# A change to a kernel

A Trainium2 kernel in Tile for eight cores. Each change is traced through the code before it is run; then its result is given, and at the end why.

## The inputs

From the reference program:

~~~python
D_MODEL = 2048
BATCH = 1
SEQ = 256
DEPTH = 1
POOL_WINDOWS = (2, 4, 8, 16)
POOL_GROUPS = 4
POOL_WIDTH = D_MODEL // 2
POOL_GROUP_DIM = POOL_WIDTH // POOL_GROUPS
GLA_HEADS = 4
GLA_KEY_DIM = D_MODEL // 2
GLA_VALUE_DIM = D_MODEL
GLA_HEAD_K = GLA_KEY_DIM // GLA_HEADS
GLA_HEAD_V = GLA_VALUE_DIM // GLA_HEADS
GLA_GATE_RANK = 16
GLA_GATE_TAU = 16.0
GLA_CHUNK = 64
D_FF = -(-8 * D_MODEL // (3 * 256)) * 256
N_BRANCHES = 2
EPS = 1e-6
IN_SIZES = (POOL_WIDTH, GLA_KEY_DIM, GLA_KEY_DIM, GLA_VALUE_DIM, GLA_GATE_RANK, GLA_VALUE_DIM, N_BRANCHES * D_MODEL)
D_IN = sum(IN_SIZES)
kernel_name = "hybrid_pool_gla_gated_block"
_drawn_inputs = setup_float32
def setup_float32(seed: int = 0) -> dict:
    key = jax.random.key(0)
    ks = jax.random.split(key, 20)
    f32 = jnp.float32
    L = DEPTH
    def nrm(k, shape, fan_in):
        return jax.random.normal(k, shape, f32) * (fan_in ** -0.5)
    def gain(k, shape):
        return 1.0 + 0.05 * jax.random.normal(k, shape, f32)
    return {
        "x": jax.random.normal(ks[0], (BATCH, SEQ, D_MODEL), f32),
        "norm_mix_pre": gain(ks[1], (L, D_MODEL)),
        "w_in": nrm(ks[2], (L, D_MODEL, D_IN), D_MODEL),
        "w_gate_up": nrm(ks[3], (L, GLA_GATE_RANK, GLA_KEY_DIM), GLA_GATE_RANK),
        "b_gate": 0.1 * jax.random.normal(ks[4], (L, GLA_KEY_DIM), f32),
        "w_pool": nrm(ks[5], (L, POOL_GROUPS, POOL_GROUP_DIM, POOL_GROUP_DIM), POOL_GROUP_DIM),
        "pool_scale": gain(ks[6], (L, POOL_WIDTH)),
        "gla_norm": gain(ks[7], (L, GLA_HEAD_V)),
        "w_branch_a": nrm(ks[8], (L, POOL_WIDTH, D_MODEL), POOL_WIDTH),
        "w_branch_b": nrm(ks[9], (L, GLA_VALUE_DIM, D_MODEL), GLA_VALUE_DIM),
        "b_branch_gates": 0.01 * jax.random.normal(ks[10], (L, N_BRANCHES, D_MODEL), f32),
        "w_out": nrm(ks[11], (L, D_MODEL, D_MODEL), D_MODEL),
        "norm_mix_post": gain(ks[12], (L, D_MODEL)),
        "norm_ffn_pre": gain(ks[13], (L, D_MODEL)),
        "w_ffn_gate": nrm(ks[14], (L, D_MODEL, D_FF), D_MODEL),
        "w_ffn_up": nrm(ks[15], (L, D_MODEL, D_FF), D_MODEL),
        "w_ffn_down": nrm(ks[16], (L, D_FF, D_MODEL), D_FF),
        "norm_ffn_post": gain(ks[17], (L, D_MODEL)),
    }
def setup_float32(seed=0):
    import zlib
    import numpy as np
    out = dict(_drawn_inputs(seed))
    spreads = {}
    factors = {'b_gate': 2.943, 'b_branch_gates': 8.0}
    for name, (base, spread) in spreads.items():
        noise = np.random.default_rng([zlib.crc32(name.encode()), seed]).standard_normal(out[name].shape)
        drawn = base * np.exp(spread * noise) if base else spread * noise
        out[name] = __import__('jax').numpy.asarray(drawn.astype(out[name].dtype))
    for name, factor in factors.items():
        out[name] = (out[name] * factor).astype(out[name].dtype)
    return out
def setup_inputs():
    return {k: jnp.asarray(v).astype(jnp.bfloat16) for k, v in setup_float32(0).items()}
~~~

## The kernel

This version passes the check below. Lines that stand in the diff are not repeated here, as marked.

~~~python
import numpy as np
import concourse.bass as bass
from concourse import mybir
C8 = ("core_a", "core_b", "hbm")
F32 = mybir.dt.float32
BF = mybir.dt.bfloat16
I32 = mybir.dt.int32
U8 = mybir.dt.uint8
A = mybir.AluOpType
ACT = mybir.ActivationFunctionType
GROUPS = [list(range(8))]
EPS = 1e-6
D = 2048
P = 128
WINS = (2, 4, 8, 16)
SIZES = (64, 32, 16, 8, 4, 2, 1)
def input_shard_spec():
    return {
        "w_gate_up": (None, None, C8),
        "b_gate": (None, C8),
        "w_pool": (None, ("core_a", "core_b"), None, "hbm"),
        "pool_scale": (None, C8),
        "gla_norm": (None, "hbm"),
        "w_branch_a": (None, None, C8),
        "w_branch_b": (None, None, C8),
        "b_branch_gates": (None, None, C8),
        "w_out": (None, C8, None),
        "w_ffn_gate": (None, None, C8),
        "w_ffn_up": (None, None, C8),
        "w_ffn_down": (None, C8, None),
    }
def _consts():
    import ml_dtypes
    bf = ml_dtypes.bfloat16
    t = np.arange(P)
    cm = np.zeros((P, 9, P), np.float32)
    mk = np.zeros((P, 8, P), np.uint8)
    for l, s in enumerate(SIZES):
        for i in range(P):
            r = (i // (2 * s)) * 2 * s + s - 1
            if i > r:
                cm[r + 1 : i + 1, l, i] = 1
                mk[r - s + 1 : r + 1, l, i] = 1
            else:
                cm[i + 1 : r + 1, l, i] = 1
    cm[:, 7, :] = t[:, None] > t[None, :]
    cm[:, 8, :] = t[:, None] <= t[None, :]
    mk[:, 7, :] = np.eye(P)
    cm /= 16.0
    pool = np.zeros((8, P, 384), np.float32)
    for c in range(8):
        w = WINS[c // 2]
        full = np.zeros((256, 256), np.float32)
        for i in range(256):
            lo = max(i + 1 - w, 0)
            full[lo : i + 1, i] = 1.0 / (i + 1 - lo)
            full[i, i] -= 1.0
        pool[c, :, :256] = full[:128]
        pool[c, :, 256:] = full[128:, 128:]
    b8 = (t[:, None] // 8 == t[None, :] // 8).astype(np.float32)
    ident = np.eye(P, dtype=np.float32)
    return (
        cm.reshape(P, 9 * P).astype(bf),
        mk.reshape(P, 8 * P),
        pool.reshape(8 * P, 384).astype(bf),
        b8,
        ident,
        ident.astype(bf),
    )
def kernel(tc, ins, outs):
    nc = tc.nc
    cm_np, mk_np, pool_np, b8_np, idf_np, idb_np = _consts()
    cm_d = nc.inline_tensor(cm_np, "c_levels")
    mk_d = nc.inline_tensor(mk_np, "c_masks")
    pl_d = nc.inline_tensor(pool_np, "c_pool")
    b8_d = nc.inline_tensor(b8_np, "c_grp")
    idf_d = nc.inline_tensor(idf_np, "c_idf")
    idb_d = nc.inline_tensor(idb_np, "c_idb")
    x = ins["x"][0]
    w_in = ins["w_in"][0]
    out = outs[0][0]
    from contextlib import ExitStack
    with ExitStack() as st:
        sb = st.enter_context(tc.sbuf_pool(name="sb", bufs=1))
        ps = st.enter_context(tc.psum_pool(name="ps", bufs=8))
        def bank(dt=F32):
            return ps.tile([P, 512 if dt == F32 else 1024], dt, tag="b", name="bank")
        cnt = [0]
        def sbt(shape, dt=BF, name=None, **kw):
            cnt[0] += 1
            size = int(np.prod(shape[1:])) * (4 if dt in (F32, I32) else 2)
# ... lines 92 to 98 stand in the diff
            nc.vector.tensor_scalar(v[:], ssq, inv_n, EPS, A.mult, A.add)
            nc.vector.tensor_scalar(
                t[:].bitcast(I32), v[:].bitcast(I32), 1, -1, A.logical_shift_right, A.bitwise_xor
            )
            nc.vector.tensor_tensor(y[:].bitcast(I32), t[:].bitcast(I32), magic[:, 0:n], A.add)
            for it in range(3):
                nc.vector.tensor_tensor(t[:], y[:], y[:], A.mult)
# ... lines 106 to 223 stand in the diff
            for a in range(0, 16, 4):
                pt = bank(BF)
                for j in range(4):
                    nc.tensor.transpose(
                        pt[:, j * P : (j + 1) * P], x_sb[h][:, (a + j) * P : (a + j + 1) * P], idb[:]
                    )
                nc.vector.tensor_tensor(
                    hT[:, a : a + 4, h * P : (h + 1) * P],
                    pt[:, 0:512].rearrange("p (a t) -> p a t", a=4),
                    gpf[:, a : a + 4].unsqueeze(2).broadcast_to([P, 4, P]),
                    A.mult,
# ... lines 235 to 242 stand in the diff
        Rb = sbt([P, 256], F32, "Rb")
        nc.vector.tensor_copy(Rb[:], rb_ps[:, 0:256])
        def natural(w, n, h, dst_bank, off=0):
            for k in range(16):
                nc.tensor.matmul(
                    dst_bank[:, off : off + n], hT[:, k, h * P : (h + 1) * P], w[:, k, :],
                    start=(k == 0), stop=(k == 15),
                )
        def tform(w, lo, m, dst_bank, off=0):
            for k in range(16):
                lh = w[:, k, lo : lo + m]
                nc.tensor.matmul(dst_bank[0:m, off : off + 256], lh, hT[:, k, :], start=(k == 0), stop=(k == 15))
        V = sbt([P, 2, 256], BF, "V")
        for h in range(2):
            b = bank()
            natural(wv, 256, h, b)
            nc.scalar.activation(V[:, h, :], b[:, 0:256], ACT.Copy, scale=rx[:, h : h + 1])
        glrT = sbt([33, 256], BF, "glrT")
        nc.gpsimd.memset(glrT[:], 0.0)
        nc.gpsimd.memset(glrT[32:33, :], 1.0)
        b = bank()
        for k in range(16):
            nc.tensor.matmul(b[0:16, 0:256], wglr[:, k // 2, k % 2, :], hT[:, k, :], start=(k == 0), stop=(k == 15))
        nc.vector.tensor_tensor(glrT[0:16, :], b[0:16, 0:256], Rb[0:16, :], A.mult)
        qT = sbt([P, 256], BF, "qT")
        b = bank()
        tform(wqk, 0, P, b)
        nc.vector.scalar_tensor_tensor(qT[:], b[:, 0:256], 1.0 / 16.0, Rb[:], A.mult, A.mult)
        kT = sbt([P, 256], BF, "kT")
        b = bank()
        tform(wqk, P, P, b)
        nc.vector.tensor_tensor(kT[:], b[:, 0:256], Rb[:], A.mult)
        zb = bank()
        for h in range(2):
            nc.tensor.matmul(zb[:, h * P : (h + 1) * P], glrT[:, h * P : (h + 1) * P], wgu[:], start=True, stop=True)
        za = sbt([P, 256], F32, "za")
        nc.scalar.activation(za[:], zb[:, 0:256], ACT.Abs)
        nc.scalar.activation(za[:], za[:], ACT.Exp, scale=-1.0)
        nc.scalar.activation(za[:], za[:], ACT.Ln, bias=1.0)
        la = sbt([P, 256], F32, "la")
# ... lines 283 to 333 stand in the diff
            b = bank()
            natural(wp, P, h, b)
            nc.scalar.activation(pn[:, h, :], b[:, 0:P], ACT.Copy, scale=rx[:, h : h + 1])
        b = bank()
        nc.tensor.matmul(b[:, 0:256], pn[:, 0, :], plm[:, 0:256], start=True, stop=False)
# ... lines 339 to 350 stand in the diff
        for vb in range(2):
# ... lines 352 to 366 stand in the diff
        nc.vector.tensor_copy(psf[:], pscale[:])
        o2 = sbt([P, 2, 2, P], BF, "o2")
        for h in range(2):
            tk = slice(h * P, (h + 1) * P)
            b = bank()
            for vb in range(2):
                vs = slice(vb * P, (vb + 1) * P)
                if h == 0:
                    nc.tensor.matmul(b[:, vs], V[:, 0, vs], AT[:, 0:P], start=True, stop=True)
                else:
                    nc.tensor.matmul(b[:, vs], V[:, 0, vs], AT[:, 256:384], start=True, stop=False)
                    nc.tensor.matmul(b[:, vs], V[:, 1, vs], AT[:, P:256], start=False, stop=True)
            nc.scalar.activation(o2[:, h, :, :], b[:, 0:256].rearrange("p (a t) -> p a t", a=2), ACT.Square)
            for vb in range(2):
                nc.vector.scalar_tensor_tensor(
                    pay2[h][:, vb * P : (vb + 1) * P], b[:, vb * P : (vb + 1) * P], gnf[:, vb : vb + 1],
                    sr[:, vb, tk], A.mult, A.mult,
                )
# ... lines 385 to 391 stand in the diff
            b = bank()
            for vb in range(2):
# ... lines 394 to 400 stand in the diff
            ssq = sbt([P, 4], F32)
            sv = ev2[h][:, :, 384:386].rearrange("p (a z) o -> p a z o", z=2)
            nc.vector.tensor_reduce(ssq[:], sv, mybir.AxisListType.XY, A.add)
            rh = sbt([P, 4], F32)
            rsqrt(rh[:], ssq[:], 1.0 / 512, 4)
            ba = bank()
# ... lines 407 to 413 stand in the diff
                    bb = bank()
                off = (hd % 2) * 256
                for q in range(4):
                    R, vb = 2 * hd + q // 2, q % 2
                    nc.tensor.matmul(
                        bb[:, off : off + 256], ev2[h][:, R, vb * P : (vb + 1) * P], wb[:, 2 * R + vb, :],
                        start=(q == 0), stop=(q == 3),
                    )
                if hd == 0:
                    nc.vector.tensor_scalar(yb[:], bb[:, off : off + 256], rh[:, 0:1], None, A.mult)
                else:
# ... lines 425 to 438 stand in the diff
                    nc.tensor.matmul(
                        b[:, :], mT[:, kb * P : (kb + 1) * P], wo[:, kb, c * 512 : (c + 1) * 512],
                        start=(kb == 0), stop=(kb == 1),
                    )
                if c % 2 == 0:
# ... lines 444 to 474 stand in the diff
            for j in range(2):
                nc.tensor.transpose(pt[:, j * P : (j + 1) * P], h2[:, j * P : (j + 1) * P], idb[:])
# ... lines 477 to 499 stand in the diff
                    mw = P if j < 5 else 64
                    nc.tensor.matmul(
                        b[:, :], aT[0:mw, j, :], wd[j][0:mw, c * 512 : (c + 1) * 512],
                        start=(j == 0), stop=(j == 5),
                    )
                if c % 2 == 0:
# ... lines 506 to 523 stand in the diff
~~~

## The check

Each version is built for the chip and then run in the instruction-level simulator with its race detector on. The run must end, and the outputs must be finite and agree with the reference within bounds. A version can fail by a data race, a semaphore race, a deadlock, NaN or inf, wrong values, a read of memory that it has not written, or a refusal by the build. The simulator fills memory that was never written with NaN and refuses most reads of bytes that still belong to an earlier tile. Tile gives a tile its slot at its first write; tiles of one tag take their slots in the order in which the code first writes them, while other ready work may be reordered; a deadlock over slots is found when the kernel is built. The race detector takes semaphore waits and drains, with what follows from them, as order. Queue order serves between TensorE's matmuls and transposes, except in the row-tile case below; on another engine it does not order a compute instruction's write after an earlier compute instruction's read, whatever the distance. It also counts as data races, when nothing orders them, two engines on one PSUM bank and 32-partition quadrant, reads included; two matmuls from different row tiles of one tiling mode into one bank and quadrant; and two Pool instructions in which different Q7 cores both read or both write the same 16 partitions, the cores being counted from each operand's start partition. A wait on an engine's compute instruction covers its earlier compute instructions. Most reads of SBUF or PSUM bytes last written under another tensor's name are refused, padding included.

## Change 1, to the kernel above

~~~diff
--- before.py
+++ after.py
@@ -92,7 +92,18 @@
             if name is None and size >= 256:
                 kw = {"tag": f"r{size}", "bufs": 6}
             return sb.tile(shape, dt, name=name or f"t{cnt[0]}", **kw)
+        def after(inst, *others, sync=True):
+            kind = mybir.DependencyClass.Sync if sync else mybir.DependencyClass.NoSync
+            for o in others:
+                tc.add_manual_dep(
+                    inst.ins, o.ins.name,
+                    mybir.DependencyInfo(kind, mybir.DependencyReason.DATA), reason="order",
+                )
         def rsqrt(dst, ssq, inv_n, n):
+            t = sbt([P, n], F32)
+            nc.scalar.activation(t[:], ssq, ACT.Ln, scale=inv_n, bias=epst[:])
+            return nc.scalar.activation(dst, t[:], ACT.Exp, scale=-0.5)
+        def newton(dst, ssq, inv_n, n):
             v = sbt([P, n], F32)
             y = sbt([P, n], F32)
             t = sbt([P, n], F32)
@@ -106,118 +117,134 @@
                 nc.vector.tensor_tensor(t[:], t[:], v[:], A.mult)
                 nc.vector.tensor_scalar(t[:], t[:], -0.5, 1.5, A.mult, A.add)
                 nc.vector.tensor_tensor(dst if it == 2 else y[:], y[:], t[:], A.mult)
-        def exchange(dst, src, pattern, mode, sizes=None):
-            with tc.collective(replica_groups=GROUPS, shared_outs=[dst], sems=1) as cc:
+        def exchange(dst, src, pattern, mode, sizes=None, stream=None):
+            with tc.collective(
+                replica_groups=GROUPS, shared_outs=[dst], sems=1, stream=stream
+            ) as cc:
                 (recv,) = cc.sems
                 inc = cc.remote_dma_broadcast_einops(
                     dst, src, remote_sem=recv, sizes=sizes, **{mode: pattern}
                 )
                 cc.wait_inc(recv, inc, acquire=[dst])
+            return cc.last_trigger
+        queue = []
+        def ld(out_, in_, dep=None, depth=4):
+            d = nc.sync.dma_start(out=out_, in_=in_, allow_slow_non_contiguous=True)
+            if len(queue) >= depth:
+                after(d, queue[-depth])
+            if dep is not None:
+                after(d, dep)
+            queue.append(d)
+            return d
         pid = nc.sync.partition_id()
-        pidg = nc.gpsimd.partition_id()
         pidv = nc.vector.partition_id()
+        idb = sbt([P, P], BF, "idb")
+        nc.scalar.dma_start(out=idb[:], in_=idb_d[:, :])
         x_sb = [sbt([P, D], BF, f"x{h}", tag="xs", bufs=2) for h in range(2)]
         for h in range(2):
             nc.scalar.dma_start(out=x_sb[h][:], in_=x[h * P : (h + 1) * P, :])
         glr_own = sbt([P, 2, 16], BF, "glr_own")
-        nc.gpsimd.dma_start(
-            out=glr_own[:],
-            in_=w_in[bass.ds(pidg * 256, 256), 5120:5136].rearrange("(a p) c -> p a c", p=P),
-        )
-        idb = sbt([P, P], BF, "idb")
-        nc.scalar.dma_start(out=idb[:], in_=idb_d[:, :])
+        ld(glr_own[:], w_in[bass.ds(pid * 256, 256), 5120:5136].rearrange("(a p) c -> p a c", p=P))
+        gprow = sbt([16, P], BF, "gprow")
+        nc.scalar.dma_start(out=gprow[:], in_=ins["norm_mix_pre"][0].rearrange("(a p) -> a p", p=P))
+        def wcol(base, n, tile_, lo, step=4, dep=None):
+            for a in range(0, 16, step):
+                ld(
+                    tile_[:, a : a + step, lo : lo + n],
+                    w_in[a * P : (a + step) * P, bass.ds(base + pid * n, n)].rearrange(
+                        "(a p) c -> p a c", p=P
+                    ),
+                    dep,
+                )
+        wv = sbt([P, 16, 256], BF, "wv", tag="wv")
+        wcol(3072, 256, wv, 0)
+        wqk = sbt([P, 16, 256], BF, "wqk")
+        wcol(1024, P, wqk, 0)
+        wcol(2048, P, wqk, P)
         idf = sbt([P, P], F32, "idf")
-        nc.scalar.dma_start(out=idf[:], in_=idf_d[:, :])
-        gpre = sbt([P, 16], BF, "gpre")
-        nc.scalar.dma_start(
-            out=gpre[:], in_=ins["norm_mix_pre"][0].rearrange("(a p) -> p a", p=P),
-            allow_slow_non_contiguous=True,
-        )
+        ld(idf[:], idf_d[:, :])
         wgu = sbt([33, P], BF, "wgu")
         nc.gpsimd.memset(wgu[:], 0.0)
-        nc.scalar.dma_start(out=wgu[0:16, :], in_=ins["w_gate_up"][0])
-        nc.scalar.dma_start(out=wgu[32:33, :], in_=ins["b_gate"][:, :])
-        def wcol(name, base, n, tile_, lo):
-            nc.sync.dma_start(
-                out=tile_[:, :, lo : lo + n],
-                in_=w_in[:, bass.ds(base + pid * n, n)].rearrange("(a p) c -> p a c", p=P),
-            )
-        wv = sbt([P, 16, 256], BF, "wv", tag="wv")
-        wcol("v", 3072, 256, wv, 0)
-        wqk = sbt([P, 16, 256], BF, "wqk", tag="wqk")
-        wcol("q", 1024, P, wqk, 0)
-        wcol("k", 2048, P, wqk, P)
+        ld(wgu[0:16, :], ins["w_gate_up"][0])
+        ld(wgu[32:33, :], ins["b_gate"][:, :])
         cm = sbt([P, 9, P], BF, "cm")
-        nc.sync.dma_start(out=cm[:].rearrange("p a b -> p (a b)"), in_=cm_d[:, :])
+        ld(cm[:].rearrange("p a b -> p (a b)"), cm_d[:, :])
+        wp = sbt([P, 16, P], BF, "wp")
+        wcol(0, P, wp, 0)
+        plm = sbt([P, 384], BF, "plm")
+        ld(plm[:], pl_d[bass.ds(pid * P, P), :])
         mk = sbt([P, 8, P], U8, "mk")
-        nc.sync.dma_start(out=mk[:].rearrange("p a b -> p (a b)"), in_=mk_d[:, :])
-        wp = sbt([P, 16, P], BF, "wp", tag="wp")
-        wcol("p", 0, P, wp, 0)
-        plm = sbt([P, 384], BF, "plm")
-        nc.sync.dma_start(out=plm[:], in_=pl_d[bass.ds(pid * P, P), :])
+        ld(mk[:].rearrange("p a b -> p (a b)"), mk_d[:, :])
+        wr = sbt([P, 16, 256], BF, "wr")
+        wcol(5136, 256, wr, 0)
+        bgate = sbt([P, 2, 256], BF, "bgate")
+        ld(bgate[:], ins["b_branch_gates"][0:1].broadcast_to([P, 2, 256]))
+        gnorm = sbt([P, 2], BF, "gnorm")
+        ld(gnorm[:], ins["gla_norm"][0].rearrange("(a p) -> p a", p=P))
+        pscale = sbt([P, 1], BF, "pscale")
+        ld(pscale[:], ins["pool_scale"][0].rearrange("(p o) -> p o", o=1))
         wpool = sbt([P, 2, P], BF, "wpool")
-        nc.sync.dma_start(out=wpool[:], in_=ins["w_pool"][0, 0].rearrange("(a p) c -> p a c", p=P))
-        pscale = sbt([P, 1], BF, "pscale")
-        nc.sync.dma_start(out=pscale[:], in_=ins["pool_scale"][0].rearrange("(p o) -> p o", o=1))
-        wr = sbt([P, 16, 256], BF, "wr")
-        wcol("r", 5136, 256, wr, 0)
-        gnorm = sbt([P, 2], BF, "gnorm")
-        nc.sync.dma_start(
-            out=gnorm[:], in_=ins["gla_norm"][0].rearrange("(a p) -> p a", p=P),
-            allow_slow_non_contiguous=True,
-        )
+        ld(wpool[:], ins["w_pool"][0, 0].rearrange("(a p) c -> p a c", p=P))
         wg = sbt([P, 16, 512], BF, "wg", tag="wg")
-        wcol("g0", 7184, 256, wg, 0)
-        wcol("g1", 9232, 256, wg, 256)
-        bgate = sbt([P, 2, 256], BF, "bgate")
-        nc.sync.dma_start(out=bgate[:], in_=ins["b_branch_gates"][0:1].broadcast_to([P, 2, 256]))
-        wa = sbt([P, 8, 256], BF, "wa", tag="wp")
-        nc.sync.dma_start(out=wa[:], in_=ins["w_branch_a"][0].rearrange("(a p) c -> p a c", p=P))
+        wcol(7184, 256, wg, 0)
+        wcol(9232, 256, wg, 256)
+        wa = sbt([P, 8, 256], BF, "wa")
         wb = sbt([P, 16, 256], BF, "wb")
-        nc.sync.dma_start(out=wb[:], in_=ins["w_branch_b"][0].rearrange("(a p) c -> p a c", p=P))
-        wo = sbt([P, 2, D], BF, "wo", tag="wqk")
-        nc.sync.dma_start(out=wo[:], in_=ins["w_out"][0].rearrange("(a p) c -> p a c", p=P))
+        wo = sbt([P, 2, D], BF, "wo")
         x_own = sbt([P, 2, 256], BF, "x_own")
-        for h in range(2):
-            nc.sync.dma_start(
-                out=x_own[:, h, :],
-                in_=x[bass.ds(pid * 16 + h * P, 16), :].rearrange("p (f n) -> (p f) n", f=8),
-            )
         b8 = sbt([P, P], F32, "b8")
-        nc.sync.dma_start(out=b8[:], in_=b8_d[:, :])
-        gains = {}
-        for nm in ("norm_mix_post", "norm_ffn_pre", "norm_ffn_post"):
-            g = sbt([P, 256], BF, nm)
-            for p in range(16):
-                pass
-            src = ins[nm][0:1].rearrange("o (f n) -> o f n", f=8).broadcast_to([16, 8, 256])
-            nc.sync.dma_start(out=g[:], in_=src)
-            gains[nm] = g
+        gains = {nm: sbt([P, 256], BF, nm) for nm in ("norm_mix_post", "norm_ffn_pre", "norm_ffn_post")}
         wgate = sbt([P, 16, 704], BF, "wgate")
         wup = sbt([P, 16, 704], BF, "wup")
-        wg_v = ins["w_ffn_gate"][0].rearrange("(a p) c -> p a c", p=P)
-        wu_v = ins["w_ffn_up"][0].rearrange("(a p) c -> p a c", p=P)
-        for a in range(0, 16, 4):
-            nc.sync.dma_start(out=wgate[:, a : a + 4, :], in_=wg_v[:, a : a + 4, :])
-            nc.sync.dma_start(out=wup[:, a : a + 4, :], in_=wu_v[:, a : a + 4, :])
         wd01 = sbt([P, 2, D], BF, "wd01", tag="wv")
         wd25 = sbt([P, 4, D], BF, "wd25", tag="wg")
         wd = [wd01[:, 0], wd01[:, 1]] + [wd25[:, a] for a in range(4)]
+        def load_branch(dep=None):
+            src = ins["w_branch_a"][0].rearrange("(a p) c -> p a c", p=P)
+            for a in range(0, 8, 4):
+                ld(wa[:, a : a + 4], src[:, a : a + 4], dep)
+            src = ins["w_branch_b"][0].rearrange("(a p) c -> p a c", p=P)
+            for a in range(0, 16, 4):
+                ld(wb[:, a : a + 4], src[:, a : a + 4])
+            src = ins["w_out"][0].rearrange("(a p) c -> p a c", p=P)
+            for c in range(4):
+                ld(wo[:, :, c * 512 : (c + 1) * 512], src[:, :, c * 512 : (c + 1) * 512])
+            ld(b8[:], b8_d[:, :])
+            for h in range(2):
+                ld(
+                    x_own[:, h, :],
+                    x[bass.ds(pid * 16 + h * P, 16), :].rearrange("p (f n) -> (p f) n", f=8),
+                )
+            for nm, g in gains.items():
+                ld(g[:], ins[nm][0:1].rearrange("o (f n) -> o f n", f=8).broadcast_to([16, 8, 256]))
+        wg_v = ins["w_ffn_gate"][0].rearrange("(a p) c -> p a c", p=P)
+        wu_v = ins["w_ffn_up"][0].rearrange("(a p) c -> p a c", p=P)
         wd_v = ins["w_ffn_down"][0]
-        for a in range(5):
-            nc.sync.dma_start(out=wd[a], in_=wd_v[a * P : (a + 1) * P, :])
-        nc.sync.dma_start(out=wd25[0:64, 3, :], in_=wd_v[640:704, :])
+        def load_ffn(lo, hi, dep=None):
+            for a in range(lo, hi, 2):
+                ld(wgate[:, a : a + 2, :], wg_v[:, a : a + 2, :], dep)
+                ld(wup[:, a : a + 2, :], wu_v[:, a : a + 2, :], dep)
+        def load_down(dep=None):
+            for a in range(5):
+                ld(wd[a], wd_v[a * P : (a + 1) * P, :], dep)
+            ld(wd25[0:64, 3, :], wd_v[640:704, :], dep)
         magic = sbt([P, 8], I32, "magic")
         nc.vector.memset(magic[:], 0x5F3759DF + 1)
         onesb = sbt([P, 1], BF, "onesb")
         nc.vector.memset(onesb[:], 1.0)
+        epst = sbt([P, 1], F32, "epst")
+        nc.vector.memset(epst[:], EPS)
+        dum = sbt([P, 1], F32, "dum")
+        nc.scalar.activation(dum[:], epst[:], ACT.Ln)
         wglr = sbt([P, 8, 2, 16], BF, "wglr")
         exchange(wglr[:], glr_own[:], "R p a c -> S p R a c", "repeat")
         hT = sbt([P, 16, 256], BF, "hT")
         rx = sbt([P, 2], F32, "rx")
         ssx = sbt([P, 2], F32, "ssx")
         gpf = sbt([P, 16], F32, "gpf")
-        nc.vector.tensor_copy(gpf[:], gpre[:])
+        pt = bank(BF)
+        nc.tensor.transpose(pt[:, 0:16], gprow[:], idb[0:16, 0:16])
+        nc.vector.tensor_copy(gpf[:], pt[:, 0:16])
         junk = sbt([P, D], BF, "junk", tag="E")
         for h in range(2):
             nc.scalar.activation(junk[:], x_sb[h][:], ACT.Square, accum_out=ssx[:, h : h + 1])
@@ -235,8 +262,7 @@
                 )
         rsqrt(rx[:], ssx[:], 1.0 / D, 2)
         rxb = sbt([P, 2, P], F32, "rxb")
-        for h in range(2):
-            nc.vector.tensor_copy(rxb[:, h, :], rx[:, h : h + 1].broadcast_to([P, P]))
+        nc.vector.tensor_copy(rxb[:], rx[:].unsqueeze(2).broadcast_to([P, 2, P]))
         rb_ps = bank()
         for h in range(2):
             nc.tensor.matmul(rb_ps[:, h * P : (h + 1) * P], rxb[:, h, :], idf[:], start=True, stop=True)
@@ -283,51 +309,46 @@
         nc.vector.scalar_tensor_tensor(la[:], zb[:, 0:256], 0.0, za[:], A.min, A.subtract)
         lhi = sbt([P, 256], BF, "lhi")
         nc.vector.tensor_copy(lhi[:], la[:])
-        llo = sbt([P, 256], BF, "llo")
-        nc.vector.tensor_tensor(llo[:], la[:], lhi[:], A.subtract)
         E = sbt([P, 2, 8, P], BF, "E", tag="E")
-        for h in range(2):
+        Yk = sbt([P, 2, 8, P], BF, "Yk")
+        Yq = sbt([P, 2, 8, P], BF, "Yq")
+        for h in range(2):
+            tk = slice(h * P, (h + 1) * P)
             for g in range(2):
                 b = bank()
                 for j in range(4):
                     l = g * 4 + j
                     if l == 7:
                         l = 7 + h
-                    for n, part in enumerate((lhi, llo)):
-                        nc.tensor.matmul(
-                            b[:, j * P : (j + 1) * P], part[:, h * P : (h + 1) * P], cm[:, l, :],
-                            start=(n == 0), stop=(n == 1),
-                        )
-                nc.scalar.activation(
-                    E[:, h, g * 4 : g * 4 + 4, :], b[:, :].rearrange("p (a t) -> p a t", a=4), ACT.Exp
-                )
-        Y = sbt([P, 2, 8, P], BF, "Y")
-        for l, s in enumerate(SIZES):
-            for half, src in ((0, kT), (1, qT)):
-                for h in range(2):
-                    def vw(ap):
-                        return ap.rearrange("p (b z s) -> p b z s", z=2, s=s)[:, :, half, :]
+                    nc.tensor.matmul(
+                        b[:, j * P : (j + 1) * P], lhi[:, tk], cm[:, l, :], start=True, stop=True
+                    )
+                gs = slice(g * 4, g * 4 + 4)
+                last_exp = nc.scalar.activation(
+                    E[:, h, gs, :], b[:, :].rearrange("p (a t) -> p a t", a=4), ACT.Exp
+                )
+                for Y_, src in ((Yk, kT), (Yq, qT)):
                     nc.vector.tensor_tensor(
-                        vw(Y[:, h, l, :]), vw(E[:, h, l, :]), vw(src[:, h * P : (h + 1) * P]), A.mult
-                    )
-        nc.vector.tensor_tensor(Y[:, 0, 7, :], E[:, 0, 7, :], kT[:, 0:P], A.mult)
-        nc.vector.tensor_tensor(Y[:, 1, 7, :], E[:, 1, 7, :], qT[:, P:256], A.mult)
+                        Y_[:, h, gs, :], E[:, h, gs, :],
+                        src[:, tk].unsqueeze(1).broadcast_to([P, 4, P]), A.mult,
+                    )
         pay1 = sbt([P, 640], BF, "pay1")
         nc.gpsimd.memset(pay1[:, 0:256], 0.0)
         for l in range(8):
             b = bank()
             for h in range(2):
                 if l < 7:
-                    lh, rh = Y[:, h, l, :], Y[:, h, l, :]
+                    lh, rh = Yk[:, h, l, :], Yq[:, h, l, :]
                 else:
                     lh, rh = kT[:, h * P : (h + 1) * P], qT[:, h * P : (h + 1) * P]
                 nc.tensor.matmul(b[:, h * P : (h + 1) * P], lh, rh, start=True, stop=True)
-            for h in range(2):
-                nc.vector.copy_predicated(
-                    pay1[:, h * P : (h + 1) * P], mk[:, l, :], b[:, h * P : (h + 1) * P]
-                )
+            nc.vector.copy_predicated(
+                pay1[:, 0:256].rearrange("p (h t) -> p h t", h=2),
+                mk[:, l, :].unsqueeze(1).broadcast_to([P, 2, P]),
+                b[:, 0:256].rearrange("p (h t) -> p h t", h=2),
+            )
         b = bank()
-        nc.tensor.matmul(b[:, 0:P], Y[:, 0, 7, :], Y[:, 1, 7, :], start=True, stop=True)
+        nc.tensor.matmul(b[:, 0:P], Yk[:, 0, 7, :], Yq[:, 1, 7, :], start=True, stop=True)
         nc.vector.tensor_copy(pay1[:, 256:384], b[:, 0:P])
         pn = sbt([P, 2, P], BF, "pn")
         for h in range(2):
@@ -339,12 +360,15 @@
         nc.tensor.matmul(b[:, 128:256], pn[:, 1, :], plm[:, 256:384], start=False, stop=True)
         nc.scalar.copy(pay1[:, 384:640], b[:, 0:256])
         ev1 = sbt([P, 8, 640], BF, "ev1")
-        exchange(ev1[:], pay1[:], "R p c -> S p R c", "repeat")
-        pr = sbt([P, 2, 640], BF, "pr")
-        pairs = ev1[:].rearrange("p (g z) c -> p g (z c)", z=2)
-        nc.vector.tensor_copy(pr[:].rearrange("p z c -> p (z c)"), pairs[:, bass.ds(pidv // 2, 1), :].rearrange("p o c -> p (o c)"))
+        trig = exchange(ev1[:], pay1[:], "R p c -> S p R c", "repeat")
+        load_branch(trig)
+        own = ev1[:].rearrange("p (g z) c -> p g (z c)", z=2)[:, bass.ds(pidv // 2, 1), :].rearrange(
+            "p o c -> p (o c)"
+        )
         AT = sbt([P, 384], BF, "AT")
-        nc.vector.tensor_tensor(AT[:], pr[:, 0, 0:384], pr[:, 1, 0:384], A.add)
+        nc.vector.tensor_tensor(AT[:], own[:, 0:384], own[:, 640:1024], A.add)
+        dT = sbt([P, 2, 256], BF, "dT")
+        nc.vector.tensor_copy(dT[:], own.rearrange("p (z c) -> p z c", z=2)[:, :, 384:640])
         sr = sbt([P, 2, 256], F32, "sr")
         gnf = sbt([P, 2], F32, "gnf")
         nc.vector.tensor_copy(gnf[:], gnorm[:])
@@ -352,15 +376,16 @@
             b = bank()
             tform(wr, vb * P, P, b)
             nc.vector.tensor_tensor(sr[:, vb, :], b[:, 0:256], Rb[:], A.mult)
-            nc.scalar.activation(sr[:, vb, :], sr[:, vb, :], ACT.Silu)
+            after(nc.scalar.activation(sr[:, vb, :], sr[:, vb, :], ACT.Silu), last_exp, sync=False)
         gt = sbt([P, 2, 512], F32, "gt")
         bgf = bgate[:].rearrange("p a c -> p (a c)")
         for h in range(2):
             b = bank()
             natural(wg, 512, h, b)
             nc.vector.scalar_tensor_tensor(gt[:, h, :], b[:, :], rx[:, h : h + 1], bgf, A.mult, A.add)
-            nc.scalar.activation(gt[:, h, :], gt[:, h, :], ACT.Tanh, scale=0.5)
-            nc.gpsimd.tensor_scalar(gt[:, h, :], gt[:, h, :], 0.5, 0.5, A.mult, A.add)
+            t_gate = nc.scalar.activation(gt[:, h, :], gt[:, h, :], ACT.Tanh, scale=0.5)
+            after(t_gate, last_exp, sync=False)
+        nc.scalar.activation(dum[:], gt[:, 1, 0:1], ACT.Exp)
         pay2 = [sbt([P, 386], BF, f"pay2{h}") for h in range(2)]
         ev2 = [sbt([P, 8, 386], BF, f"ev2{h}") for h in range(2)]
         psf = sbt([P, 1], F32, "psf")
@@ -385,7 +410,7 @@
             b = bank()
             for kb in range(2):
                 nc.tensor.matmul(
-                    b[:, 0:P], wpool[:, kb, :], pr[:, kb, 384 + h * P : 384 + (h + 1) * P],
+                    b[:, 0:P], wpool[:, kb, :], dT[:, kb, h * P : (h + 1) * P],
                     start=(kb == 0), stop=(kb == 1),
                 )
             nc.vector.tensor_scalar(pay2[h][:, 256:384], b[:, 0:P], psf[:], None, A.mult)
@@ -394,7 +419,8 @@
                 nc.tensor.matmul(b[:, 0:1], o2[:, h, vb, :], onesb[:], start=(vb == 0), stop=(vb == 1))
             nc.vector.tensor_copy(pay2[h][:, 384:385], b[:, 0:1])
             nc.vector.tensor_tensor(pay2[h][:, 385:386], b[:, 0:1], pay2[h][:, 384:385], A.subtract)
-            exchange(ev2[h][:], pay2[h][:], "R p c -> S p R c", "repeat")
+            trig = exchange(ev2[h][:], pay2[h][:], "R p c -> S p R c", "repeat", stream=f"s{h}")
+            load_ffn(4 * h, 4 * h + 4, trig)
         mixp = [sbt([P, D], BF, f"mixp{h}", tag="mp", bufs=2) for h in range(2)]
         ev3 = [sbt([P, 8, 256], BF, f"ev3{h}", tag="ev3", bufs=2) for h in range(2)]
         for h in range(2):
@@ -407,7 +433,7 @@
             for R in range(8):
                 nc.tensor.matmul(ba[:, 0:256], ev2[h][:, R, 256:384], wa[:, R, :], start=(R == 0), stop=(R == 7))
             ga = sbt([P, 256], F32)
-            nc.vector.tensor_tensor(ga[:], ba[:, 0:256], gt[:, h, 0:256], A.mult)
+            nc.vector.scalar_tensor_tensor(ga[:], gt[:, h, 0:256], 1.0, ba[:, 0:256], A.add, A.mult)
             yb = sbt([P, 256], F32)
             for hd in range(4):
                 if hd % 2 == 0:
@@ -425,14 +451,14 @@
                     nc.vector.scalar_tensor_tensor(
                         yb[:], bb[:, off : off + 256], rh[:, hd : hd + 1], yb[:], A.mult, A.add
                     )
-            nc.vector.tensor_tensor(yb[:], yb[:], gt[:, h, 256:512], A.mult)
+            nc.vector.scalar_tensor_tensor(yb[:], gt[:, h, 256:512], 1.0, yb[:], A.add, A.mult)
             m = sbt([P, 256], BF)
             nc.vector.tensor_tensor(m[:], yb[:], ga[:], A.add)
             pt = bank(BF)
             for j in range(2):
                 nc.tensor.transpose(pt[:, j * P : (j + 1) * P], m[:, j * P : (j + 1) * P], idb[:])
             mT = sbt([P, 256], BF)
-            nc.vector.tensor_copy(mT[:], pt[:, 0:256])
+            nc.vector.tensor_scalar(mT[:], pt[:, 0:256], 0.5, None, A.mult)
             for c in range(4):
                 b = bank()
                 for kb in range(2):
@@ -444,31 +470,37 @@
                     nc.scalar.copy(mixp[h][:, c * 512 : (c + 1) * 512], b[:, :])
                 else:
                     nc.vector.tensor_copy(mixp[h][:, c * 512 : (c + 1) * 512], b[:, :])
-            exchange(ev3[h][:], mixp[h][:], "R (S p) (f n) -> S (p f) R n", "rearrange", {"f": 8})
+            trig = exchange(
+                ev3[h][:], mixp[h][:], "R (S p) (f n) -> S (p f) R n", "rearrange", {"f": 8}, f"s{h}"
+            )
+            load_ffn(8 + 4 * h, 12 + 4 * h, trig)
         def own_sum(ev):
             b = bank()
             for R in range(8):
                 nc.tensor.matmul(b[:, 0:256], idb[:], ev[:, R, :], start=(R == 0), stop=(R == 7))
             return b
-        def group_rsqrt(src):
+        def group_rsqrt(src, fn):
             sq = sbt([P, 256], F32)
             s = sbt([P, 1], F32)
             nc.scalar.activation(sq[:], src, ACT.Square, accum_out=s[:])
             g = bank()
             nc.tensor.matmul(g[:, 0:1], b8[:], s[:], start=True, stop=True)
             r = sbt([P, 1], F32)
-            rsqrt(r[:], g[:, 0:1], 1.0 / D, 1)
+            fn(r[:], g[:, 0:1], 1.0 / D, 1)
             return r
         x1 = sbt([P, 2, 256], F32, "x1")
         pay4 = [sbt([P, 2, 8, 16], BF, f"pay4{h}") for h in range(2)]
         ev4 = [sbt([P, 8, 2, 8, 16], BF, f"ev4{h}", tag="xs", bufs=2) for h in range(2)]
         for h in range(2):
             b = own_sum(ev3[h])
-            r1 = group_rsqrt(b[:, 0:256])
+            fn = newton if h else rsqrt
+            r1 = group_rsqrt(b[:, 0:256], fn)
             t = sbt([P, 256], F32)
             nc.vector.scalar_tensor_tensor(t[:], b[:, 0:256], r1[:], gains["norm_mix_post"][:], A.mult, A.mult)
             nc.vector.tensor_tensor(x1[:, h, :], t[:], x_own[:, h, :], A.add)
-            r2 = group_rsqrt(x1[:, h, :])
+            r2 = group_rsqrt(x1[:, h, :], fn)
+            if h == 0:
+                nc.scalar.activation(dum[:], r2[:], ACT.Silu)
             h2 = sbt([P, 256], BF)
             nc.vector.scalar_tensor_tensor(h2[:], x1[:, h, :], r2[:], gains["norm_ffn_pre"][:], A.mult, A.mult)
             pt = bank(BF)
@@ -477,23 +509,38 @@
             nc.vector.tensor_copy(
                 pay4[h][:], pt[:, 0:256].rearrange("q (j p f) -> q j f p", j=2, f=8)
             )
-            exchange(ev4[h][:], pay4[h][:], "R q j f p -> S q R j f p", "repeat")
+            trig = exchange(ev4[h][:], pay4[h][:], "R q j f p -> S q R j f p", "repeat", stream=f"s{h}")
+        load_down(trig)
+        wcomb = sbt([P, 16, P], BF, "wcomb", tag="E")
+        for a in range(0, 16, 4):
+            for n, w in enumerate((wgate, wup)):
+                nc.vector.tensor_copy(wcomb[:, a : a + 4, n * 64 : n * 64 + 64], w[:, a : a + 4, 640:704])
         fp = [sbt([P, D], BF, f"fp{h}", tag="mp", bufs=2) for h in range(2)]
         ev5 = [sbt([P, 8, 256], BF, f"ev5{h}", tag="ev3", bufs=2) for h in range(2)]
         for h in range(2):
             aT = sbt([P, 6, P], BF, f"aT{h}")
-            for j in range(6):
-                mw = P if j < 5 else 64
-                b = bank()
-                for n, w in enumerate((wgate, wup)):
-                    for k in range(16):
-                        nc.tensor.matmul(
-                            b[0:mw, n * P : (n + 1) * P], w[:, k, j * P : j * P + mw],
-                            ev4[h][:, :, k % 2, k // 2, :], start=(k == 0), stop=(k == 15),
-                        )
-                sg = sbt([P, P], F32)
-                nc.scalar.activation(sg[0:mw, :], b[0:mw, 0:P], ACT.Silu)
-                nc.vector.tensor_tensor(aT[0:mw, j, :], sg[0:mw, :], b[0:mw, P : 2 * P], A.mult)
+            banks = [bank() for _ in range(3)]
+            blocks = [
+                (banks[j // 2], (j % 2) * 256 + n * P, w, j * P)
+                for j in range(5)
+                for n, w in enumerate((wgate, wup))
+            ] + [(banks[2], 256, wcomb, 0)]
+            for b, off, w, lo in blocks:
+                for k in range(16):
+                    nc.tensor.matmul(
+                        b[:, off : off + P], w[:, k, lo : lo + P],
+                        ev4[h][:, :, k % 2, k // 2, :], start=(k == 0), stop=(k == 15),
+                    )
+            for jp, b in enumerate(banks):
+                nb = 2 if jp < 2 else 1
+                v = b[:, 0 : nb * 256].rearrange("p (j n t) -> p j n t", j=nb, n=2)
+                sg = sbt([P, 2, P], F32)
+                sl = nc.scalar.activation(sg[:, 0:nb, :], v[:, :, 0, :], ACT.Silu)
+                nc.vector.tensor_tensor(aT[:, 2 * jp : 2 * jp + nb, :], sg[:, 0:nb, :], v[:, :, 1, :], A.mult)
+            sl = nc.scalar.activation(sg[0:64, 1, :], b[0:64, 256:384], ACT.Silu)
+            nc.vector.tensor_tensor(aT[0:64, 5, :], sg[0:64, 1, :], b[64:128, 256:384], A.mult)
+            if h == 1:
+                nc.scalar.activation(dum[0:64, :], sg[0:64, 1, 0:1], ACT.Exp)
             for c in range(4):
                 b = bank()
                 for j in range(6):
@@ -506,18 +553,19 @@
                     nc.scalar.copy(fp[h][:, c * 512 : (c + 1) * 512], b[:, :])
                 else:
                     nc.vector.tensor_copy(fp[h][:, c * 512 : (c + 1) * 512], b[:, :])
-            exchange(ev5[h][:], fp[h][:], "R (S p) (f n) -> S (p f) R n", "rearrange", {"f": 8})
+            exchange(
+                ev5[h][:], fp[h][:], "R (S p) (f n) -> S (p f) R n", "rearrange", {"f": 8}, f"s{h}"
+            )
         ev6 = [sbt([P, 8, 256], BF, f"ev6{h}", tag="ev3", bufs=2) for h in range(2)]
         for h in range(2):
             b = own_sum(ev5[h])
-            r = group_rsqrt(b[:, 0:256])
+            r = group_rsqrt(b[:, 0:256], rsqrt if h else newton)
             t = sbt([P, 256], F32)
             nc.vector.scalar_tensor_tensor(t[:], b[:, 0:256], r[:], gains["norm_ffn_post"][:], A.mult, A.mult)
             y = sbt([P, 256], BF)
             nc.vector.tensor_tensor(y[:], t[:], x1[:, h, :], A.add)
-            exchange(ev6[h][:], y[:], "R q n -> S q R n", "repeat")
-            for R in range(8):
-                nc.sync.dma_start(
-                    out=out[h * P + R * 16 : h * P + (R + 1) * 16, :].rearrange("p (f n) -> (p f) n", f=8),
-                    in_=ev6[h][:, R, :],
-                )
+            exchange(ev6[h][:], y[:], "R q n -> S q R n", "repeat", stream=f"s{h}")
+            nc.sync.dma_start(
+                out=out[h * P : (h + 1) * P, :].rearrange("(R p) (f n) -> (p f) R n", p=16, f=8),
+                in_=ev6[h][:],
+            )
~~~

### Trace

1. The diff, in order.
- Helpers: `after` adds manual edges. `rsqrt` becomes Ln then Exp on ScalarE, and the old body is now `newton`. `exchange` takes `stream` and returns `cc.last_trigger`. `ld` chains sync loads four deep.
- Loads: `glr_own` moves from gpsimd to sync. `gprow` [16,128] replaces `gpre`. `wa` loses tag `wp`, and `wo` loses tag `wqk`. Branch, FFN and down loads go into functions. `epst` and `dum` are new.
- GLA: `llo` goes, `Y` becomes `Yk` and `Yq`, and `copy_predicated` covers both halves.
- Evacuation: `pr` is replaced by the view `own`, plus `dT`.
- Gates: 0.5(1+tanh) is split into `+1.0` and a later `0.5`.
- FFN: `wcomb` (tag `E`), three banks, `sg` [P,2,P]. One output DMA per half.

2. `gprow`. A [16,128] load is transposed with `idb[0:16, 0:16]` into `pt[:, 0:16]`. That is a bf16 output into a bf16 bank with an even count of 16 at unit step, and the Trainium skill's PSUM page says each element then lands at its own address. `gpf[p,a]` = gain[a*128+p], as before. `pt` columns 0..15 are written before the copy. Closed.

3. Does `rsqrt` lose its meaning? exp(-0.5*ln(ssq*inv_n+EPS)) is the inverse root. `epst` is memset before `activation(dum[:], epst[:], ACT.Ln)`. The inputs are sums of squares, so the log stays finite. The newton calls are x1 h=1 (twice) and ev5 h=0. Closed.

4. Do the split loads cover everything?
- `wcol`: a = 0,4,8,12 covers 16 row blocks.
- `load_ffn(0,4)`, `(4,8)`, `(8,12)`, `(12,16)` step by 2, so `wgate` and `wup` blocks 0..15 are all written.
- `load_branch`: `wa` a=0,4; `wb` a=0..12; `wo` c=0..3 at 512 columns each, 2048 in all.
- `load_down`: five full rows and 64 partitions of `wd25[0:64, 3, :]`, read as `aT[0:mw]` with mw=64.

No byte is read unwritten.

5. Can the load chain deadlock? `ld` number n waits for n-4, always earlier. `load_branch(trig)` waits for the ev1 trigger, which needs `pay1`, hence `wp`, `plm` and `mk`, all loaded earlier. `load_down(trig)` waits for the ev4 trigger of h=1; `wd01` needs `wv` released (V done) and `wd25` needs `wg` released (gt done), both earlier. Every edge points backward. `last_trigger` itself is builder behaviour with no printed definition.

6. Level products. For l<7 with i>r, `cm` covers r+1..i; otherwise it covers i+1..r, so E is the exponential of a nonpositive sum and both full products are finite. `mk` picks rows r-s+1..r only for i>r, the same entries as before. At l=7, h=0 uses level 7 with `Yk`, h=1 uses level 8 with `Yq`, and the cross matmul reads `Yk[:,0,7]` and `Yq[:,1,7]`, both written. Dropping `llo` leaves bf16 rounding of each log gate, divided by 16 and summed over at most 128 tokens: a small relative error. The predicated copy has one PSUM input, and `pay1[:, 0:256]` is memset first. Closed.

7. `own`. The pair view has 1280 columns: 0:384 and 640:1024 are the two A parts, and 384:640 of each z is the pool part. `dT[:, kb, h*P:...]` equals the old `pr[:, kb, 384+h*P:...]`. Right.

8. Gates. (1+tanh)*ba and (1+tanh)*yb sum to `m`, and `mT` multiplies by 0.5, so the factor is restored. Each `scalar_tensor_tensor` has at most one PSUM tensor. Closed.

9. FFN. Blocks: j=0,1 in bank 0, j=2,3 in bank 1, j=4 at banks[2] columns 0:256, `wcomb` at 256:384. Each group runs k=0..15 to its stop before the next start in that bank, so clearing bits harms no open sum. `wcomb` columns 0:64 are gate and 64:128 up, so the product reads `sg[0:64,1]` (SBUF) and `b[64:128,256:384]` (PSUM). Only one input is in SBUF, so the mixed-quadrant hang of two SBUF inputs cannot arise. ScalarE and VectorE share bank 2; Tile serializes two engines on one bank. Closed.

10. Output. `(R p) (f n) -> (p f) R n` gives strides 256 for (p f) and 16*2048 for R, matching `ev6[q, R, n]`. Closed.

11. Space: the change unshares `wa` (4096) and `wo` (8192) and adds 4096 for the second Y, so a total is due. Bytes per partition, each name or tag times its slots:
- x 8192, wv 8192, wqk 8192, wp 4096, wr 8192, wg 16384, wa 4096, wb 8192, wo 8192: 73728.
- wgate and wup 45056: 118784.
- idb 256, idf 512, b8 512, gprow 256, wgu 256, cm 2304, plm 768, mk 1024, bgate 1024, wpool 512, x_own 1024, gains 1536, wglr 512, glr_own 64: 10560, giving 129344.
- hT 8192, E 4096, rxb 1024, Rb 1024, V 1024, glrT/qT/kT 1536, za and la 2048, lhi 512, Yk and Yq 8192: 27648, giving 156992.
- pay1 1280, pn 512, ev1 10240, AT 768, dT 1024, sr 2048, gt 4096, pay2 1600, ev2 12352, o2 1024: 34944, giving 191936.
- mp 8192, ev3 8192, x1 2048, pay4 1024, aT 3072: 22528, giving 214464.
- r1024 six slots 6144, r512 six slots 3072: 223680.
- Scalars padded to 32 bytes: about 1400, giving about 225100.

12. Against which limit? The Trainium skill's SBUF page gives 224 KiB (229376) active and about 208 KiB (212992) usable once the DMA-descriptor scratch is taken. The total exceeds the latter by about 12 KB and is under the former by about 4 KB.

13. Does the passing code contradict the 208 KiB figure? Removing wa 4096, wo 8192, one Y 4096, dT 1024 and gprow/epst/dum about 300, and adding llo 512, pr 2560 and more small `rsqrt` tiles (about 400), gives about 210900. That fits 212992 with about 2 KB left, so the old kernel agrees with the smaller limit, and it issued a gpsimd DMA that needs the scratch. Nothing printed in the new kernel returns the scratch, although it no longer issues an ordinary gpsimd DMA.

14. Weighing. The traced data paths, loads, bank uses and shapes close. The remaining fault is space: with the reserve held, the pool needs about 225100 of 212992 bytes and the build should refuse it before anything runs. The doubt is whether the builder keeps the reserve here; without it the kernel fits and would pass. The forecast is a refusal for lack of space.

Verdict before the run: the build refuses it (chance of passing: 42 in 100).

### Result

The version was refused by the build.

~~~text
ValueError: Not enough space for pool "sb" with 219.78125 kb per partition, max_allocated=0 in MemoryType.SB. There was 207.8740234375 kb per partition left
Pool allocated at kernel.py:95
~~~

## Trying a fix

Steps 11 and 12 found this fault: pool "sb" asks for 219.78125 kb and 207.8740234375 kb are left, about 11.91 kb short. Giving `wa` and `wo` their own slots costs 12 kb. A repair must return that; `wp` and `wqk` match in size and are dead by `trig`.

~~~diff
--- before.py
+++ after.py
@@ -159,5 +159,5 @@
         wv = sbt([P, 16, 256], BF, "wv", tag="wv")
         wcol(3072, 256, wv, 0)
-        wqk = sbt([P, 16, 256], BF, "wqk")
+        wqk = sbt([P, 16, 256], BF, "wqk", tag="wqk")
         wcol(1024, P, wqk, 0)
         wcol(2048, P, wqk, P)
@@ -170,5 +170,5 @@
         cm = sbt([P, 9, P], BF, "cm")
         ld(cm[:].rearrange("p a b -> p (a b)"), cm_d[:, :])
-        wp = sbt([P, 16, P], BF, "wp")
+        wp = sbt([P, 16, P], BF, "wp", tag="wp")
         wcol(0, P, wp, 0)
         plm = sbt([P, 384], BF, "plm")
@@ -189,7 +189,7 @@
         wcol(7184, 256, wg, 0)
         wcol(9232, 256, wg, 256)
-        wa = sbt([P, 8, 256], BF, "wa")
+        wa = sbt([P, 8, 256], BF, "wa", tag="wp")
         wb = sbt([P, 16, 256], BF, "wb")
-        wo = sbt([P, 2, D], BF, "wo")
+        wo = sbt([P, 2, D], BF, "wo", tag="wqk")
         x_own = sbt([P, 2, 256], BF, "x_own")
         b8 = sbt([P, P], F32, "b8")
~~~

Sharing returns 4096 and 8192 bytes, so the pool needs 207.78125 kb of 207.8740234375 kb, 95 bytes to spare. Both old tiles feed `pay1`, whose trigger comes before `load_branch`, so the slot waits point backward. The refusal hid everything after it: the two collective streams, the manual edges on `last_trigger` and the numerical effect of dropping `llo` remain untested, which keeps real doubt. Chance of passing: 75 in 100.

The patched version passed the check.

The run confirms that 12 kb returned to pool "sb" is enough, and that the streams and the `last_trigger` edges pass the check; it was not made on a chip. The patch cures the fault. It gives up the separate slots of `wa` and `wo`, whose loads now wait for the last reads of `wp` and `wqk`. `wb`, of the same size as `wo`, could take tag `wqk` in its place.

## Why change 1 failed

Without `offset=`, tiles of different tags in one pool each take their own slots, so the tags' sizes, each times its slots, add up, and the build refuses a sum above what is left. The limit comes from the message; the Trainium skill's SBUF page gives about 208 KiB after the descriptor scratch. Before the change the shared tags of `wo` and `wa` protected the pool: that kernel recounts to about 210816 bytes, 2047 below the limit. The change adds 14240: 12288 for the separate slots of `wa` and `wo`, and 1952 net for all the rest, which the old margin would have covered.

On a chip. The build refuses this version, so no program exists and nothing reaches a chip.

The trace in hindsight. The forecast was right. Steps 11 and 12 decided it: the sum "about 225100" lies 44 bytes above the build's 225056, and its remainder for small tiles, "about 1400", is 1376. Step 13 supplied the check that mattered, that the passing kernel fits with the reserve held.

The result settles the doubt in step 14, whether the builder keeps the reserve: 212863 bytes were left, 129 below the 212992 used. Step 5 rested on `last_trigger`, which no printed line defines; the refusal does not test that, but the patched version keeps it and passed. The trace named no second fault, and the run of the patched version showed none.

To carry over. When a change drops a pool tag that let two large weights share a slot, or puts two full-size tiles in place of one, add up the whole pool in bytes per partition against the space left after the DMA scratch, and recount the passing kernel the same way to test which limit applies.
